# A change to a kernel

A Trainium2 kernel in Tile for eight cores. Each change is traced through the code before it is run; then its result is given, and at the end why.

## The inputs

From the reference program:

~~~python
D_MODEL = 1024
BATCH = 1
SEQ = 512
DEPTH = 1
GRID_W = 64
HEAD_DIM = 64
N_Q_HEADS = 8
N_KV_HEADS = 2
Q_PER_KV = N_Q_HEADS // N_KV_HEADS
ATTN_WIDTH = N_Q_HEADS * HEAD_DIM
KV_WIDTH = N_KV_HEADS * HEAD_DIM
Q_BLOCK = 128
ROPE_THETA = 10000.0
AXIAL_DIM = HEAD_DIM // 2
SSD_D_INNER = D_MODEL
SSD_HEADDIM = 64
SSD_HEADS = SSD_D_INNER // SSD_HEADDIM
SSD_GROUPS = 2
SSD_HEADS_PER_GROUP = SSD_HEADS // SSD_GROUPS
SSD_STATE = 128
CONV_K = 5
CHUNK = 128
CONV_CH = SSD_D_INNER + 2 * SSD_GROUPS * SSD_STATE
N_BRANCH = 2
D_FF = ((8 * D_MODEL // 3 + 255) // 256) * 256
EPS = 1e-6
IN_SPLITS = (ATTN_WIDTH, KV_WIDTH, KV_WIDTH, SSD_D_INNER, CONV_CH, 2 * SSD_HEADS, N_BRANCH * D_MODEL)
D_IN_PROJ = sum(IN_SPLITS)
kernel_name = "hybrid_gqa_ssd_gated_sandwich_block"
_drawn_inputs = setup_float32
def setup_float32(seed: int = 0) -> dict:
    key = jax.random.key(0)
    ks = jax.random.split(key, 24)
    L = DEPTH
    nrm = lambda k, shape, fan_in: jax.random.normal(k, shape, jnp.float32) * fan_in ** -0.5
    gain = lambda k, shape: 1.0 + 0.05 * jax.random.normal(k, shape, jnp.float32)
    dt0 = jnp.exp(jax.random.uniform(ks[6], (2, L, SSD_HEADS), jnp.float32, math.log(1e-3), math.log(1e-1)))
    dt_bias = dt0 + jnp.log(-jnp.expm1(-dt0))
    a_log = jnp.log(jax.random.uniform(ks[7], (2, L, SSD_HEADS), jnp.float32, 1.0, 16.0))
    return {
        "x": jax.random.normal(ks[0], (BATCH, SEQ, D_MODEL), jnp.float32),
        "w_in": nrm(ks[1], (L, D_MODEL, D_IN_PROJ), D_MODEL),
        "q_norm": gain(ks[2], (L, HEAD_DIM)),
        "k_norm": gain(ks[3], (L, HEAD_DIM)),
        "conv_w": nrm(ks[4], (L, CONV_K, CONV_CH), CONV_K),
        "conv_b": 0.02 * jax.random.normal(ks[5], (L, CONV_CH), jnp.float32),
        "dt_bias_f": dt_bias[0],
        "dt_bias_b": dt_bias[1],
        "a_log_f": a_log[0],
        "a_log_b": a_log[1],
        "d_skip": 1.0 + 0.1 * jax.random.normal(ks[8], (L, SSD_HEADS), jnp.float32),
        "ssd_norm": gain(ks[9], (L, SSD_D_INNER)),
        "w_attn_proj": nrm(ks[10], (L, ATTN_WIDTH, D_MODEL), ATTN_WIDTH),
        "w_ssd_proj": nrm(ks[11], (L, SSD_D_INNER, D_MODEL), SSD_D_INNER),
        "w_out": nrm(ks[12], (L, D_MODEL, D_MODEL), D_MODEL),
        "norm1_pre": gain(ks[13], (L, D_MODEL)),
        "norm1_post": gain(ks[14], (L, D_MODEL)),
        "norm2_pre": gain(ks[15], (L, D_MODEL)),
        "norm2_post": gain(ks[16], (L, D_MODEL)),
        "w_gate_up": nrm(ks[17], (L, D_MODEL, 2 * D_FF), D_MODEL),
        "w_down": nrm(ks[18], (L, D_FF, D_MODEL), D_FF),
    }
def setup_float32(seed=0):
    import zlib
    import numpy as np
    out = dict(_drawn_inputs(seed))
    spreads = {}
    factors = {'q_norm': 8.0, 'k_norm': 8.0, 'conv_b': 2.845}
    for name, (base, spread) in spreads.items():
        noise = np.random.default_rng([zlib.crc32(name.encode()), seed]).standard_normal(out[name].shape)
        drawn = base * np.exp(spread * noise) if base else spread * noise
        out[name] = __import__('jax').numpy.asarray(drawn.astype(out[name].dtype))
    for name, factor in factors.items():
        out[name] = (out[name] * factor).astype(out[name].dtype)
    return out
def setup_inputs():
    return {k: jnp.asarray(v).astype(jnp.bfloat16) for k, v in setup_float32(0).items()}
~~~

## The kernel

This version passes the check below. Parts that the changes do not touch are left out, as marked.

~~~python
import numpy as np
import ml_dtypes
import concourse.bass as bass
from concourse import mybir
F32 = mybir.dt.float32
BF = mybir.dt.bfloat16
ALU = mybir.AluOpType
ACT = mybir.ActivationFunctionType
AX = mybir.AxisListType
GROUPS = [list(range(8))]
EPS = 1e-6
def input_shard_spec():
    return {}
def _consts():
    p = np.arange(128)
    mf = (p[:, None] <= p[None, :]).astype(float)
    mb = (p[:, None] >= p[None, :]).astype(float)
    sel = np.zeros((128, 4, 128))
    for h in range(4):
        sel[h * 3:h * 3 + 3, h, :] = 1.0
    inv = 10000.0 ** (-np.arange(0, 32, 2, dtype=np.float32) / 32)
    ang = np.zeros((128, 4, 2, 16), np.float32)
# ... lines 23 to 30 left out
def kernel(tc, ins, outs):
    nc = tc.nc
    pe, dve, act, pool, sp = nc.tensor, nc.vector, nc.scalar, nc.gpsimd, nc.sync
# ... lines 34 to 41 left out
    with (tc.sbuf_pool(name="sb", bufs=1) as sb, tc.psum_pool(name="ps", bufs=8) as ps,
          tc.manual_schedule(engines={mybir.EngineType.Activation, mybir.EngineType.PE,
                                      mybir.EngineType.DVE, mybir.EngineType.Pool})):
        def T(shape, dt, name, tag=None):
            return sb.tile(shape, dt, name=name, tag=tag or name)
        def P(shape=(128, 512), dt=F32, tag="bank"):
            return ps.tile(list(shape), dt, name=tag, tag=tag, bufs=6 if tag == "bank" else 2)
        def A():
            return P(tag="acc")
        rga = T([128, 8, 64], BF, "rga")
        rgs = T([128, 8, 64], BF, "rgs")
        ry = T([128, 8, 64], BF, "ry")
        ra = T([128, 8, 64], BF, "ra")
        hall = [T([128, 8, 2, 64], BF, f"hall{j}") for j in range(4)]
        rpart = [T([128, 8, 2, 64], BF, f"rpart{j}") for j in range(4)]
        rout = T([128, 8, 512], BF, "rout")
        shared = [rga, rgs, ry, ra] + hall + rpart + [rout]
        def tmp(name):
            return sb.tile([128, 512], F32, name=name, tag="tmp", bufs=4)
        zero = T([128, 512], BF, "zero")
        dve.memset(zero[:], 0.0)
        def warm(n):
            b = P()
            for _ in range(n):
                pe.matmul(b[:], lhsT=zero[:, 0:128], rhs=zero[:], start=True, stop=True)
        xs = [T([128, 1024], BF, f"x{t}", f"big{t}") for t in range(4)]
        for t in range(4):
            sp.dma_start(out=xs[t][:], in_=x[t * 128:(t + 1) * 128, :])
        cb = T([128, 1280], BF, "cb")
        cf = T([128, 256], F32, "cf")
        pool.dma_start(out=cb[:, 0:256], in_=cb_d[:, 0:256])
        pr = T([64, 128], BF, "pr")
        prn = T([32, 128], BF, "prn")
        dve.memset(pr[32:64, :], 0.0)
        sp.dma_start(out=pr[0:8, :], in_=ins["norm1_pre"][0].rearrange("(a b) -> a b", b=128))
        gqk = T([128, 2, 64], BF, "gqk")
        pool.dma_start(out=gqk[:, 0, :], in_=ins["q_norm"][0].partition_broadcast(128))
        pool.dma_start(out=gqk[:, 1, :], in_=ins["k_norm"][0].partition_broadcast(128))
# ... lines 80 to 89 left out
        for h in range(2):
            pool.dma_start(out=dsk[h * 64:(h + 1) * 64, :],
                           in_=ins["d_skip"][0, bass.ds(pid * 2 + h, 1)].partition_broadcast(64))
        def wcols(tile, dst, off, n, eng=sp):
            eng.dma_start(out=tile[:, :, dst:dst + n],
                          in_=w_in[:, bass.ds(off, n)].rearrange("(k p) c -> p k c", p=128))
# ... lines 96 to 100 left out
        wga = T([128, 8, 128], BF, "wga")
# ... lines 102 to 124 left out
        xo = T([64, 1024], BF, "xo")
# ... lines 126 to 128 left out
        sp.dma_start(out=wsp[:], in_=ins["w_ssd_proj"][0].rearrange("(k p) c -> p k c", p=128))
        sp.dma_start(out=xo[:], in_=x[bass.ds(pid * 64, 64), :])
        sp.dma_start(out=wo[:], in_=ins["w_out"][0].rearrange("(k p) c -> p k c", p=128))
        wgu = ins["w_gate_up"][0]
        sp.dma_start(out=wg[:], in_=wgu[:, bass.ds(pid * 352, 352)].rearrange("(k p) c -> p k c", p=128))
        sp.dma_start(out=wu[:], in_=wgu[:, bass.ds(2816 + pid * 352, 352)].rearrange("(k p) c -> p k c", p=128))
        wdn = ins["w_down"][0]
        sp.dma_start(out=wd[:, 0:2, :], in_=wdn[bass.ds(pid * 352, 256), :].rearrange("(k p) c -> p k c", p=128))
        sp.dma_start(out=wd[0:96, 2, :], in_=wdn[bass.ds(pid * 352 + 256, 96), :])
        ident, ones, triF, triB, bigF, bigB = (cb[:, i * 128:(i + 1) * 128] for i in range(6))
        sel = cb[0:12, 768:1280].rearrange("p (h m) -> p h m", h=4)
        cosv, sinv = (cf[:, 128 * i:128 + 128 * i].rearrange("p (b a i) -> p b a i", b=4, a=2)
                      for i in range(2))
        epst = T([128, 1], F32, "epst")
        dve.memset(epst[:], EPS)
        LNEXP, SILU, EXP = "natural_log_exp_and_others", "silu_and_others", "exp_and_others"
        def rsqrt(dst, src, scale, n):
            v = sb.tile([128, 64], F32, name="rsq", tag="rsq", bufs=4)
            act.activation(v[:, 0:n], src, ACT.Ln, scale=scale, bias=epst[:])
            act.activation(dst, v[:, 0:n], ACT.Exp, scale=-0.5)
# ... lines 149 to 163 left out
        sst = T([128, 4], F32, "sst")
        rst = T([128, 4], F32, "rst")
        drs = T([128, 4, 128], BF, "drs")
        warm(12)
        def squares(t):
            scr = tmp("scr")[:].bitcast(BF)
            act.activation(scr[:, 0:512], xs[t][:, 0:512], ACT.Square, accum_out=ssq[:, t, 0:1])
            dve.scalar_tensor_tensor(scr[:, 512:1024], xs[t][:, 512:1024], 1.0, xs[t][:, 512:1024],
                                     ALU.mult, ALU.mult, accum_out=ssq[:, t, 1:2])
        def scales(p):
            q = slice(2 * p, 2 * p + 2)
            dve.tensor_tensor(sst[:, q], ssq[:, q, 0], ssq[:, q, 1], ALU.add)
            rsqrt(rst[:, q], sst[:, q], 1.0 / 1024, 2)
        def diags(p):
            for t in (2 * p, 2 * p + 1):
                dve.tensor_scalar(drs[:, t, :], ident, rst[:, t:t + 1], None, ALU.mult)
        squares(0)
        squares(1)
        scales(0)
        squares(2)
        diags(0)
        g1 = T([128, 8], F32, "g1")
        tp = P((128, 8), BF)
        pe.transpose(tp[:], pr[0:8, :], ident[0:8, 0:8])
        dve.tensor_copy(g1[:], tp[:])
        squares(3)
        xT = T([128, 8, 512], BF, "xT")
        xb = [P() if k < 6 else A() for k in range(8)]
        def flip_x(p):
            for k in range(8):
                for t in (2 * p, 2 * p + 1):
                    pe.matmul(xb[k][:, t * 128:(t + 1) * 128], lhsT=xs[t][:, k * 128:(k + 1) * 128], rhs=drs[:, t, :],
                              start=True, stop=True)
        def evac_x(p, ks):
            n = slice(256 * p, 256 * p + 256)
            for k in ks:
                if k % 2 == 0:
                    dve.tensor_scalar(xT[:, k, n], xb[k][:, n], g1[:, k:k + 1], None, ALU.mult)
                else:
                    act.activation(xT[:, k, n], xb[k][:, n], ACT.Copy, scale=g1[:, k:k + 1])
        flip_x(0)
        evac_x(0, range(4))
        scales(1)
        evac_x(0, (5, 7))
        diags(1)
        flip_x(1)
        evac_x(0, (4, 6))
        evac_x(1, range(8))
        act.activation(ea[:], p4[:, 1, :], ACT.Exp)
        dskf = T([128, 1], F32, "dskf")
        pool.tensor_copy(dskf[:], dsk[:])
        prT = T([128, 64], F32, "prT")
        tp = P((128, 64), BF)
        pe.transpose(tp[:], pr[:], ident[0:64, 0:64])
        dve.tensor_copy(prT[:, 40:60], tp[:, 40:60])
        v1 = T([128, 4, 64], BF, "v1")
        dtr = T([128, 4, 4], F32, "dtr")
        stk = T([128, 4, 384], BF, "stk")
        qb = []
        for hb in range(2):
# ... lines 224 to 230 left out
        H = []
        for hb in range(2):
            v = qb[hb]
            bs = slice(2 * hb, 2 * hb + 2)
            sq = T([128, 2, 2, 64], F32, f"sq{hb}")
            qkv = v[:, :, 0:128].rearrange("p b (j d) -> p b j d", j=2)
            act.activation(sq[:], qkv, ACT.Square)
            act.activation(v1[:, bs, :], v[:, :, 128:192], ACT.Copy)
            t1 = T([128, 2, 2, 64], F32, f"qc{hb}")
            t2 = T([128, 2, 128], F32, f"qs{hb}")
            dve.tensor_tensor(t1[:], qkv, cosg[:, bs], ALU.mult)
# ... lines 242 to 244 left out
                dve.tensor_tensor(ov[:, :, :, h, :], rv[:, :, :, 1 - h, :], gv[:, :, :, h, :], ALU.mult)
            dve.tensor_tensor(dtr[:, bs, :], v[:, :, 192:196], p4[:, 0:1, :].broadcast_to([128, 2, 4]), ALU.add)
            H.append((bs, sq, t1, t2, ov))
        dt = T([128, 4, 4], F32, "dt")
        dta = T([128, 4, 4], F32, "dta")
        R_ = []
        for hb in range(2):
# ... lines 252 to 263 left out
        for hb in range(2):
# ... lines 265 to 273 left out
        for sv, qf in H:
            dve.tensor_tensor(sv[:, :, :, 1, :], qf[:], sv[:, :, :, 0, :], ALU.subtract)
        def proj(w):
            b = P()
            for k in range(8):
                pe.matmul(b[:], lhsT=w[:, k, :], rhs=xT[:, k, :], start=(k == 0), stop=(k == 7))
            return b
# ... lines 281 to 286 left out
        def convproj(j):
            b = proj((wx, wB, wC)[j])
            u = T([128, 516], BF, f"u{'xBC'[j]}")
            pool.memset(u[:, 0:2], 0.0)
            pool.memset(u[:, 514:516], 0.0)
            if j == 1:
                dve.tensor_copy(u[:, 2:514], b[:])
            else:
                act.activation(u[:, 2:514], b[:], ACT.Copy)
            us.append(u)
        def split3(src, nm):
            a3 = T([128, 4, 4, 3], BF, nm)
            r = [src] + [T([128, 4, 4], F32, f"{nm}r{i}") for i in range(2)]
            for i in range(3):
                dve.tensor_copy(a3[:, :, :, i], r[i][:])
                if i < 2:
                    dve.tensor_tensor(r[i + 1][:], r[i][:], a3[:, :, :, i], ALU.subtract)
            return a3
# ... lines 305 to 314 left out
        QQ = T([128, 512], BF, "QQ")
        KK = T([128, 512], BF, "KK")
        QL = T([64, 512], BF, "QL")
# ... lines 318 to 320 left out
        convproj(2)
        d3 = split3(adt, "d3")
        apos = T([128, 4, 4], F32, "apos")
        R = T([12, 512], BF, "R")
        abig = [T([128, 4, 128], F32, f"abig{c}", ["wx", "cosg", "sing", None][c]) for c in range(4)]
        def cumsums():
            cs = P()
            csv = cs[:, 0:48].rearrange("p (b h c) -> p b h c", b=4, h=4)
            for d, tri in ((0, triF), (1, triB)):
                h = slice(2 * d, 2 * d + 2)
                pe.matmul(csv[:, :, h, :], lhsT=tri, rhs=d3[:, :, h, :], start=True, stop=False)
                for j in range(1, 4) if d else range(3):
                    o_, n = (slice(0, j), j) if d else (slice(j + 1, 4), 3 - j)
                    pe.matmul(csv[:, o_, h, :], lhsT=ones, rhs=d3[:, j:j + 1, h, :].broadcast_to([128, n, 2, 3]),
                              start=False, stop=(j == 2 + d))
            dve.tensor_reduce(apos[:], csv, AX.X, ALU.add)
            for c in (2, 0, 3, 1):
                pool.tensor_tensor(abig[c][:], (bigB if c >= 2 else bigF).unsqueeze(1).broadcast_to([128, 4, 128]),
                                   apos[:, :, c].unsqueeze(2).broadcast_to([128, 4, 128]), ALU.subtract)
            return split3(apos, "a3")
        def rows(a3):
            rT = P((12, 512), BF)
            for b in range(4):
                pe.transpose(rT[:, b * 128:(b + 1) * 128], a3[:, b, :, :].rearrange("p h s -> p (h s)"), ident)
            dve.tensor_copy(R[:], rT[:])
# ... lines 346 to 348 left out
        ptT = [None] * 4
        def score(b):
            n = slice(b * 128, b * 128 + 128)
            s = P()
            pe.matmul(s[:], lhsT=QQ[:, n], rhs=KK[:], start=True, stop=False)
            pe.matmul(s[:], lhsT=QL[:, n], rhs=KK[0:64, :], start=False, stop=True)
            negm = T([128, 1], F32, f"negm{b}")
            dve.tensor_reduce(negm[:], s[:], AX.X, ALU.max, negate=True)
            pb = T([128, 512], BF, f"pb{b}")
            psum = T([128, 1], F32, f"psum{b}")
            act.activation(pb[:], s[:], ACT.Exp, bias=negm[:], accum_out=psum[:])
            pbs[b] = pb, psum
        def soft(b):
            pb, psum = pbs[b]
            dve.reciprocal(psum[:], psum[:])
            dve.tensor_scalar(pb[:], pb[:], psum[:], None, ALU.mult)
        def flip(b):
            pt_ = P((128, 512), BF)
            for c in range(4):
                pe.transpose(pt_[:, c * 128:(c + 1) * 128], pbs[b][0][:, c * 128:(c + 1) * 128], ident)
            pT = T([128, 512], BF, f"pT{b}")
            dve.tensor_copy(pT[:], pt_[:])
            ptT[b] = pT
        def pv(b):
            for c in range(4):
                pe.matmul(o[0:64, b * 128:b * 128 + 128], lhsT=v1[:, c, :], rhs=ptT[b][:, c * 128:(c + 1) * 128],
                          start=(c == 0), stop=(c == 3))
        def convmm(j):
            c = P()
            for tap in range(5):
                pe.matmul(c[:], lhsT=diag[:, j * 5 + tap, :], rhs=us[j][:, tap:tap + 512],
                          start=(tap == 0), stop=(tap == 4))
            cps[j] = c
        def convact(j):
            s = T([128, 512], BF, f"s{'xBC'[j]}")
            act.activation(s[:], cps[j][:], ACT.Silu, bias=prT[:, 57 + j:58 + j])
            conv[j] = s
        with tc.collective(replica_groups=GROUPS, shared_outs=[t[:] for t in shared], sems=14) as cc:
            A2A = "R P S F -> S P R F"
            score(0)
            score(1)
            convmm(1)
            a3 = cumsums()
            score(2)
            soft(0)
            score(3)
            soft(1)
            rows(a3)
            convmm(2)
            o = A()
            flip(0)
            act.preload_act_table_set(SILU)
# ... lines 401 to 410 left out
            pv(1)
            def decay(h):
                banks = []
                for d in (1, 0):
                    c = 2 * d + h
                    al = P()
                    pe.matmul(al[:], lhsT=sel[:, c, :], rhs=R[:], start=True, stop=True)
                    df = tmp("df")
                    dve.tensor_tensor(df[:], al[:], abig[c][:].rearrange("p b l -> p (b l)"), ALU.add)
                    banks.append((al, df))
                return banks
            CBs = []
            for b in range(4):
                s = P()
                pe.matmul(s[:], lhsT=conv[1][:, b * 128:(b + 1) * 128], rhs=conv[2][:], start=True, stop=True)
# ... lines 426 to 429 left out
                    dve.tensor_copy(t[:], s[:])
                CBs.append(t)
            flip(3)
            xcT = conv[0]
            xp = P((128, 512), BF)
            for b in range(4):
                pe.transpose(xp[:, b * 128:(b + 1) * 128], xcT[:, b * 128:(b + 1) * 128], ident)
            pv(2)
            banks0 = decay(0)
            xd = []
            for d in range(2):
                t = T([128, 4, 2, 64], BF, f"xd{d}")
                dve.tensor_tensor(t[:], xp[:].rearrange("p (b h f) -> p b h f", b=4, h=2),
                                  dt[:, :, 2 * d:2 * d + 2].unsqueeze(3).broadcast_to([128, 4, 2, 64]), ALU.mult)
                xd.append(t)
            banks1 = decay(1)
            pv(3)
            y = A()
            pe.matmul(y[:], lhsT=ddsk[:], rhs=xcT[:], start=True, stop=False)
            def decays(h, banks, E):
                (bb, db), (bf, df) = banks
                for b in range(4):
                    n = 128 * b
                    e = E[:, 640 * b:640 * b + 640]
                    if b > 0:
                        act.activation(e[:, 0:n], bb[:, 0:n], ACT.Exp, scale=-1.0, bias=apos[:, b, 2 + h:3 + h])
                    if b < 3:
                        act.activation(e[:, n + 256:640], bf[:, n + 128:512], ACT.Exp, scale=-1.0,
                                       bias=apos[:, b, h:h + 1])
                    if b == 1:
                        for d, bk in ((0, db), (1, df)):
                            act.activation(E[:].rearrange("p (b f) -> p b f", b=4)[:, :, 128 * d:128 * d + 128],
                                           bk[:].rearrange("p (b l) -> p b l", b=4), ACT.Exp, scale=-1.0)
            def mix(h, E):
                for b in range(4):
                    n = 128 * b
                    e = E[:, 640 * b:640 * b + 640]
                    m = sb.tile([128, 640], BF, name="m", tag="m", bufs=4)
                    dve.tensor_tensor(m[:, 0:n + 128], e[:, 0:n + 128], CBs[b][:, 0:n + 128], ALU.mult)
                    dve.tensor_tensor(m[:, n + 128:640], e[:, n + 128:640], CBs[b][:, n:512], ALU.mult)
                    pe.matmul(y[64 * h:64 * h + 64, n:512], lhsT=xd[0][:, b, h, :], rhs=m[:, n + 128:640],
                              start=False, stop=False)
                    pe.matmul(y[64 * h:64 * h + 64, 0:n + 128], lhsT=xd[1][:, b, h, :], rhs=m[:, 0:n + 128],
                              start=False, stop=(b == 3))
            def gate_act(i, b, dst):
                th = T([128, 512], BF, f"th{i}")
                act.activation(th[:], b[:], ACT.Tanh, scale=0.5)
                g = T([128, 8, 64], BF, f"g{i}")
                dve.tensor_scalar(g[:].rearrange("p s f -> p (s f)"), th[:], 0.5, 0.5, ALU.mult, ALU.add)
                inc = cc.remote_dma_broadcast_einops(dst[:], g[:], remote_sem=cc.sems[i], rearrange=A2A)
                cc.wait_inc(cc.sems[i], inc, acquire=[dst[:]])
            E0, E1 = (T([128, 3072], BF, f"E{h}") for h in range(2))
            decays(0, banks0, E0)
            zb = proj(wz)
            def wide(t):
                return t[:].rearrange("p s f -> p (s f)")
            xoT = T([128, 8, 64], BF, "xoT", "pT1")
            tp = P((128, 512), BF)
            for k in range(8):
                pe.transpose(tp[:, k * 64:(k + 1) * 64], xo[:, k * 128:(k + 1) * 128], ident[0:64, 0:64])
            act.activation(wide(xoT), tp[:], ACT.Copy)
            gT = T([128, 32], F32, "gT")
            gTb = T([128, 32], BF, "gTb")
            tp = P((128, 32), BF)
            pe.transpose(tp[:], prn[:], ident[0:32, 0:32])
            dve.tensor_copy(gT[:], tp[:])
            dve.tensor_copy(gTb[:], tp[:])
            ao = T([64, 8, 64], BF, "ao")
            act.activation(ao[:].rearrange("p s f -> p (s f)"), o[0:64, :], ACT.Copy)
            inc = sum(cc.remote_dma_broadcast_einops(ra[64 * j:64 * j + 64], ao[:], remote_sem=cc.sems[2],
                                                     rearrange=A2A) for j in range(2))
            cc.wait_inc(cc.sems[2], inc, acquire=[ra[:]])
            ga_ = proj(wga)
            mix(0, E0)
            decays(1, banks1, E1)
            tz = T([128, 512], BF, "tz")
            sz = T([128, 512], BF, "sz")
            act.activation(tz[:], zb[:], ACT.Tanh, scale=0.5)
            dve.scalar_tensor_tensor(sz[:], tz[:], 1.0, zb[:], ALU.add, ALU.mult)
            gate_act(0, ga_, rga)
            gs_ = proj(wgs)
            mix(1, E1)
            gate_act(1, gs_, rgs)
            aps = [None, None]
            def attn_proj():
                aps[:] = [P(), P()]
                for c in range(4):
                    for k in range(8):
                        for h in range(2):
                            p_ = slice(64 * h, 64 * h + 64)
                            pe.matmul(aps[h][:, c * 64:(c + 1) * 64], lhsT=wap[p_, k, c * 128:c * 128 + 128],
                                      rhs=ra[p_, k, :], start=(k == 0), stop=(k == 7))
            yz = T([128, 8, 64], BF, "yz", "pb3")
            dve.scalar_tensor_tensor(yz[:].rearrange("p s f -> p (s f)"), y[:], 0.5, sz[:], ALU.mult, ALU.mult)
            attn_proj()
            act.preload_act_table_set(LNEXP)
            inc = cc.remote_dma_broadcast_einops(ry[:], yz[:], remote_sem=cc.sems[3], rearrange=A2A)
            cc.wait_inc(cc.sems[3], inc, acquire=[ry[:]])
            def rsums(b, src, k):
                pe.matmul(b[:, 0:64], lhsT=ones, rhs=src[:, k, :], start=(k == 0), stop=(k == 7))
            def rstd_of(b, nm):
                rb = T([128, 64], BF, f"rstdb{nm}")
                rsqrt(rb[:], b[:, 0:64], 1.0 / 1024, 64)
                return rb[:].unsqueeze(1)
            def gain(c, h, src=None):
                c = c - 8 + 4 * h
                return (src or gT)[:, c:c + 4].unsqueeze(2).broadcast_to([128, 4, 64])
            def bank4(b):
                return b[:, 0:256].rearrange("p (s f) -> p s f", s=4)
            def bank3(b):
                return b[:].rearrange("p (s f) -> p s f", s=8)
            def half_(t, h):
                return t[:, 4 * h:4 * h + 4, :]
            def project(w, rhs, h, b=None, cs=range(4)):
                b = b or P()
                for c in cs:
                    for k in range(8):
                        pe.matmul(b[:, c * 64:(c + 1) * 64], lhsT=w[:, k, (4 * h + c) * 128:(4 * h + c) * 128 + 128],
                                  rhs=rhs[:, k, :], start=(k == 0), stop=(k == 7))
                return b
# ... lines 550 to 596 left out
                dve.tensor_tensor(half_(xg, h), half_(x1, h), gain(16, h), ALU.mult)
            warm(5)
            rr = rstd_of(b, "2").broadcast_to([128, 2, 64])
            h2 = [T([128, 2, 64], BF, f"h2{j}") for j in range(4)]
            for j in range(4):
                dve.tensor_tensor(h2[j][:], xg[:, 2 * j:2 * j + 2, :], rr, ALU.mult)
                inc = cc.remote_dma_broadcast_einops(
                    hall[j][:].rearrange("p r k f -> p r (k f)"), h2[j][:].rearrange("p k f -> p (k f)"),
                    remote_sem=cc.sems[4 + j], repeat="R P F -> S P R F")
                cc.wait_inc(cc.sems[4 + j], inc, acquire=[hall[j][:]])
            act.preload_act_table_set(SILU)
            gu = [P() for _ in range(6)]
            def gate_up(k, m):
                n = 128 if m < 2 else 96
                for q, w in ((0, wg), (3, wu)):
                    pe.matmul(gu[q + m][0:n, :], lhsT=w[:, k, m * 128:m * 128 + n], rhs=hall[k // 2][:, :, k % 2, :],
                              start=(k == 0), stop=(k == 7))
# ... lines 614 to 622 left out
                act.activation(sg[0:n, :], gu[m][0:n, :], ACT.Silu)
                dve.tensor_tensor(fa[0:n, m, :], gu[3 + m][0:n, :], sg[0:n, :], ALU.mult)
            act.preload_act_table_set(LNEXP)
            pt = [T([128, 8, 2, 64], BF, f"pt{j}", f"big{j}") for j in range(4)]
            def down(bk, c, m):
                n = 128 if m < 2 else 96
                pe.matmul(bk[:], lhsT=wd[0:n, m, c * 128:(c + 1) * 128], rhs=fa[0:n, m, :],
                          start=(m == 0), stop=(m == 2))
            dbs = [A(), A()] + [P() for _ in range(6)]
            order = ([(c, m) for m in range(2) for c in range(2)] + [(2, 0), (3, 0), (0, 2), (1, 2), (2, 1), (3, 1), (2, 2), (3, 2)]
                     + [(c, m) for c in range(4, 8) for m in range(3)])
            for c, m in order:
                down(dbs[c], c, m)
                if m < 2:
                    continue
                dst = pt[c // 2][:, :, c % 2, :]
                if c % 2 == 0:
                    act.activation(dst, bank3(dbs[c]), ACT.Copy)
                else:
                    dve.tensor_copy(dst, bank3(dbs[c]))
                    j = c // 2
                    inc = cc.remote_dma_broadcast_einops(
                        rpart[j][:].rearrange("p r k f -> p r (k f)"), pt[j][:].rearrange("p s k f -> p s (k f)"),
                        remote_sem=cc.sems[8 + j], rearrange=A2A)
                    cc.wait_inc(cc.sems[8 + j], inc, acquire=[rpart[j][:]])
            s3 = T([128, 8, 64], BF, "s3", "qf1")
            fg = tmp("fg")[:].rearrange("p (s f) -> p s f", s=8)
            oT = T([128, 8, 64], BF, "oT", "sq0")
            b = A()
            for j in range(4):
                f = P((128, 128))
                n = slice(0, 128)
                for r in range(8):
                    pe.matmul(f[:, n], lhsT=ident, rhs=rpart[j][:, r, :, :].rearrange("p k f -> p (k f)"),
                              start=(r == 0), stop=(r == 7))
                act.activation(s3[:, 2 * j:2 * j + 2, :].rearrange("p s f -> p (s f)"), f[:, n], ACT.Square)
                dve.tensor_tensor(fg[:, 2 * j:2 * j + 2, :], f[:, n].rearrange("p (s f) -> p s f", s=2),
                                  gT[:, 16 + 2 * j:18 + 2 * j].unsqueeze(2).broadcast_to([128, 2, 64]), ALU.mult)
                for k in (2 * j, 2 * j + 1):
                    rsums(b, s3, k)
            rr = rstd_of(b, "3").broadcast_to(B4)
            for h in range(2):
                dve.tensor_tensor(half_(fg, h), half_(fg, h), rr, ALU.mult)
                dve.tensor_tensor(half_(oT, h), half_(fg, h), half_(x1, h), ALU.add)
            fo = T([128, 512], BF, "fo", "pT2")
            tp = P((128, 512), BF)
            for j in range(2):
                h = slice(64 * j, 64 * j + 64)
                for k in range(4):
                    pe.transpose(tp[h, k * 128:(k + 1) * 128], oT[:, j * 4 + k, :], ident)
                if j == 0:
                    act.activation(fo[h, :], tp[h, :], ACT.Copy)
                else:
                    dve.tensor_copy(fo[h, :], tp[h, :])
                inc = cc.remote_dma_broadcast_einops(rout[h], fo[h, :], remote_sem=cc.sems[12 + j],
                                                     repeat="R P F -> S P R F")
                cc.wait_inc(cc.sems[12 + j], inc, acquire=[rout[h]])
                sp.dma_start(out=out[:, j * 512:(j + 1) * 512].rearrange("(r p) f -> p r f", p=64), in_=rout[h])
~~~

## The check

Each version is built for the chip and then run in the instruction-level simulator with its race detector on. The run must end, and the outputs must be finite and agree with the reference within bounds. A version can fail by a data race, a semaphore race, a deadlock, NaN or inf, wrong values, a read of memory that it has not written, or a refusal by the build. The simulator fills memory that was never written with NaN and refuses most reads of bytes that still belong to an earlier tile. Tile gives a tile its slot at its first write; tiles of one tag take their slots in the order in which the code first writes them, while other ready work may be reordered; a deadlock over slots is found when the kernel is built.

## Change 1, to the kernel above

~~~diff
--- before.py
+++ after.py
@@ -53,9 +53,9 @@
         ry = T([128, 8, 64], BF, "ry")
         ra = T([128, 8, 64], BF, "ra")
         hall = [T([128, 8, 2, 64], BF, f"hall{j}") for j in range(4)]
-        rpart = [T([128, 8, 2, 64], BF, f"rpart{j}") for j in range(4)]
-        rout = T([128, 8, 512], BF, "rout")
-        shared = [rga, rgs, ry, ra] + hall + rpart + [rout]
+        rpart = [T([128, 8, 2 if j < 3 else 1, 64], BF, f"rpart{j}") for j in range(5)]
+        rout = [T([128, 8, 256], BF, f"rout{j}") for j in range(2)]
+        shared = [rga, rgs, ry, ra] + hall + rpart + rout
         def tmp(name):
             return sb.tile([128, 512], F32, name=name, tag="tmp", bufs=4)
         zero = T([128, 512], BF, "zero")
@@ -64,16 +64,17 @@
             b = P()
             for _ in range(n):
                 pe.matmul(b[:], lhsT=zero[:, 0:128], rhs=zero[:], start=True, stop=True)
+        pr = T([64, 128], BF, "pr")
+        prn = T([32, 128], BF, "prn")
+        dve.memset(pr[32:64, :], 0.0)
         xs = [T([128, 1024], BF, f"x{t}", f"big{t}") for t in range(4)]
         for t in range(4):
             sp.dma_start(out=xs[t][:], in_=x[t * 128:(t + 1) * 128, :])
+            if t == 0:
+                sp.dma_start(out=pr[0:8, :], in_=ins["norm1_pre"][0].rearrange("(a b) -> a b", b=128))
         cb = T([128, 1280], BF, "cb")
         cf = T([128, 256], F32, "cf")
         pool.dma_start(out=cb[:, 0:256], in_=cb_d[:, 0:256])
-        pr = T([64, 128], BF, "pr")
-        prn = T([32, 128], BF, "prn")
-        dve.memset(pr[32:64, :], 0.0)
-        sp.dma_start(out=pr[0:8, :], in_=ins["norm1_pre"][0].rearrange("(a b) -> a b", b=128))
         gqk = T([128, 2, 64], BF, "gqk")
         pool.dma_start(out=gqk[:, 0, :], in_=ins["q_norm"][0].partition_broadcast(128))
         pool.dma_start(out=gqk[:, 1, :], in_=ins["k_norm"][0].partition_broadcast(128))
@@ -135,6 +136,10 @@
         wdn = ins["w_down"][0]
         sp.dma_start(out=wd[:, 0:2, :], in_=wdn[bass.ds(pid * 352, 256), :].rearrange("(k p) c -> p k c", p=128))
         sp.dma_start(out=wd[0:96, 2, :], in_=wdn[bass.ds(pid * 352 + 256, 96), :])
+        gpost = T([128, 512], BF, "gpost")
+        for h in range(2):
+            sp.dma_start(out=gpost[64 * h:64 * h + 64, :],
+                         in_=ins["norm2_post"][0][512 * h:512 * h + 512].partition_broadcast(64))
         ident, ones, triF, triB, bigF, bigB = (cb[:, i * 128:(i + 1) * 128] for i in range(6))
         sel = cb[0:12, 768:1280].rearrange("p (h m) -> p h m", h=4)
         cosv, sinv = (cf[:, 128 * i:128 + 128 * i].rearrange("p (b a i) -> p b a i", b=4, a=2)
@@ -164,7 +169,7 @@
         sst = T([128, 4], F32, "sst")
         rst = T([128, 4], F32, "rst")
         drs = T([128, 4, 128], BF, "drs")
-        warm(12)
+        warm(10)
         def squares(t):
             scr = tmp("scr")[:].bitcast(BF)
             act.activation(scr[:, 0:512], xs[t][:, 0:512], ACT.Square, accum_out=ssq[:, t, 0:1])
@@ -202,12 +207,11 @@
                 else:
                     act.activation(xT[:, k, n], xb[k][:, n], ACT.Copy, scale=g1[:, k:k + 1])
         flip_x(0)
+        scales(1)
         evac_x(0, range(4))
-        scales(1)
-        evac_x(0, (5, 7))
         diags(1)
+        evac_x(0, range(4, 8))
         flip_x(1)
-        evac_x(0, (4, 6))
         evac_x(1, range(8))
         act.activation(ea[:], p4[:, 1, :], ACT.Exp)
         dskf = T([128, 1], F32, "dskf")
@@ -235,7 +239,6 @@
             sq = T([128, 2, 2, 64], F32, f"sq{hb}")
             qkv = v[:, :, 0:128].rearrange("p b (j d) -> p b j d", j=2)
             act.activation(sq[:], qkv, ACT.Square)
-            act.activation(v1[:, bs, :], v[:, :, 128:192], ACT.Copy)
             t1 = T([128, 2, 2, 64], F32, f"qc{hb}")
             t2 = T([128, 2, 128], F32, f"qs{hb}")
             dve.tensor_tensor(t1[:], qkv, cosg[:, bs], ALU.mult)
@@ -245,6 +248,8 @@
                 dve.tensor_tensor(ov[:, :, :, h, :], rv[:, :, :, 1 - h, :], gv[:, :, :, h, :], ALU.mult)
             dve.tensor_tensor(dtr[:, bs, :], v[:, :, 192:196], p4[:, 0:1, :].broadcast_to([128, 2, 4]), ALU.add)
             H.append((bs, sq, t1, t2, ov))
+        for hb in range(2):
+            act.activation(v1[:, 2 * hb:2 * hb + 2, :], qb[hb][:, :, 128:192], ACT.Copy)
         dt = T([128, 4, 4], F32, "dt")
         dta = T([128, 4, 4], F32, "dta")
         R_ = []
@@ -321,6 +326,10 @@
         convproj(2)
         d3 = split3(adt, "d3")
         apos = T([128, 4, 4], F32, "apos")
+        adts = T([128, 4, 4], F32, "adts")
+        lndt = T([128, 4, 4], F32, "lndt")
+        dve.tensor_scalar(lndt[:], dt[:], 1e-37, None, ALU.max)
+        act.activation(lndt[:], lndt[:], ACT.Ln)
         R = T([12, 512], BF, "R")
         abig = [T([128, 4, 128], F32, f"abig{c}", ["wx", "cosg", "sing", None][c]) for c in range(4)]
         def cumsums():
@@ -334,9 +343,10 @@
                     pe.matmul(csv[:, o_, h, :], lhsT=ones, rhs=d3[:, j:j + 1, h, :].broadcast_to([128, n, 2, 3]),
                               start=False, stop=(j == 2 + d))
             dve.tensor_reduce(apos[:], csv, AX.X, ALU.add)
+            dve.tensor_tensor(adts[:], apos[:], lndt[:], ALU.add)
             for c in (2, 0, 3, 1):
                 pool.tensor_tensor(abig[c][:], (bigB if c >= 2 else bigF).unsqueeze(1).broadcast_to([128, 4, 128]),
-                                   apos[:, :, c].unsqueeze(2).broadcast_to([128, 4, 128]), ALU.subtract)
+                                   adts[:, :, c].unsqueeze(2).broadcast_to([128, 4, 128]), ALU.subtract)
             return split3(apos, "a3")
         def rows(a3):
             rT = P((12, 512), BF)
@@ -383,18 +393,18 @@
             s = T([128, 512], BF, f"s{'xBC'[j]}")
             act.activation(s[:], cps[j][:], ACT.Silu, bias=prT[:, 57 + j:58 + j])
             conv[j] = s
-        with tc.collective(replica_groups=GROUPS, shared_outs=[t[:] for t in shared], sems=14) as cc:
+        with tc.collective(replica_groups=GROUPS, shared_outs=[t[:] for t in shared], sems=15) as cc:
             A2A = "R P S F -> S P R F"
             score(0)
             score(1)
+            score(2)
+            score(3)
             convmm(1)
+            soft(0)
             a3 = cumsums()
-            score(2)
-            soft(0)
-            score(3)
             soft(1)
+            convmm(2)
             rows(a3)
-            convmm(2)
             o = A()
             flip(0)
             act.preload_act_table_set(SILU)
@@ -419,6 +429,7 @@
                     dve.tensor_tensor(df[:], al[:], abig[c][:].rearrange("p b l -> p (b l)"), ALU.add)
                     banks.append((al, df))
                 return banks
+            banks0 = decay(0)
             CBs = []
             for b in range(4):
                 s = P()
@@ -430,46 +441,42 @@
                     dve.tensor_copy(t[:], s[:])
                 CBs.append(t)
             flip(3)
+            pv(2)
             xcT = conv[0]
             xp = P((128, 512), BF)
             for b in range(4):
                 pe.transpose(xp[:, b * 128:(b + 1) * 128], xcT[:, b * 128:(b + 1) * 128], ident)
-            pv(2)
-            banks0 = decay(0)
-            xd = []
-            for d in range(2):
-                t = T([128, 4, 2, 64], BF, f"xd{d}")
-                dve.tensor_tensor(t[:], xp[:].rearrange("p (b h f) -> p b h f", b=4, h=2),
-                                  dt[:, :, 2 * d:2 * d + 2].unsqueeze(3).broadcast_to([128, 4, 2, 64]), ALU.mult)
-                xd.append(t)
+            xd = T([128, 512], BF, "xd")
+            dve.tensor_copy(xd[:], xp[:])
             banks1 = decay(1)
             pv(3)
             y = A()
             pe.matmul(y[:], lhsT=ddsk[:], rhs=xcT[:], start=True, stop=False)
             def decays(h, banks, E):
                 (bb, db), (bf, df) = banks
+                ef = T([128, 512], BF, f"ef{h}", f"pb{h}")
+                dg = E[:].rearrange("p (b f) -> p b f", b=4)[:, :, 0:128]
+                def diagonal():
+                    act.activation(dg, db[:].rearrange("p (b l) -> p b l", b=4), ACT.Exp, scale=-1.0)
+                    act.activation(ef[:], df[:], ACT.Exp, scale=-1.0)
+                    dve.tensor_tensor(dg, dg, ef[:].rearrange("p (b l) -> p b l", b=4), ALU.add)
+                if h:
+                    diagonal()
                 for b in range(4):
                     n = 128 * b
-                    e = E[:, 640 * b:640 * b + 640]
+                    e = E[:, 512 * b:512 * b + 512]
                     if b > 0:
-                        act.activation(e[:, 0:n], bb[:, 0:n], ACT.Exp, scale=-1.0, bias=apos[:, b, 2 + h:3 + h])
+                        act.activation(e[:, 0:n], bb[:, 0:n], ACT.Exp, scale=-1.0, bias=adts[:, b, 2 + h:3 + h])
                     if b < 3:
-                        act.activation(e[:, n + 256:640], bf[:, n + 128:512], ACT.Exp, scale=-1.0,
-                                       bias=apos[:, b, h:h + 1])
-                    if b == 1:
-                        for d, bk in ((0, db), (1, df)):
-                            act.activation(E[:].rearrange("p (b f) -> p b f", b=4)[:, :, 128 * d:128 * d + 128],
-                                           bk[:].rearrange("p (b l) -> p b l", b=4), ACT.Exp, scale=-1.0)
+                        act.activation(e[:, n + 128:512], bf[:, n + 128:512], ACT.Exp, scale=-1.0,
+                                       bias=adts[:, b, h:h + 1])
+                    if b == 1 and not h:
+                        diagonal()
             def mix(h, E):
                 for b in range(4):
-                    n = 128 * b
-                    e = E[:, 640 * b:640 * b + 640]
-                    m = sb.tile([128, 640], BF, name="m", tag="m", bufs=4)
-                    dve.tensor_tensor(m[:, 0:n + 128], e[:, 0:n + 128], CBs[b][:, 0:n + 128], ALU.mult)
-                    dve.tensor_tensor(m[:, n + 128:640], e[:, n + 128:640], CBs[b][:, n:512], ALU.mult)
-                    pe.matmul(y[64 * h:64 * h + 64, n:512], lhsT=xd[0][:, b, h, :], rhs=m[:, n + 128:640],
-                              start=False, stop=False)
-                    pe.matmul(y[64 * h:64 * h + 64, 0:n + 128], lhsT=xd[1][:, b, h, :], rhs=m[:, 0:n + 128],
+                    m = sb.tile([128, 512], BF, name="m", tag="m", bufs=4)
+                    dve.tensor_tensor(m[:], E[:, 512 * b:512 * b + 512], CBs[b][:], ALU.mult)
+                    pe.matmul(y[64 * h:64 * h + 64, :], lhsT=xd[:, b * 128 + h * 64:b * 128 + h * 64 + 64], rhs=m[:],
                               start=False, stop=(b == 3))
             def gate_act(i, b, dst):
                 th = T([128, 512], BF, f"th{i}")
@@ -478,38 +485,36 @@
                 dve.tensor_scalar(g[:].rearrange("p s f -> p (s f)"), th[:], 0.5, 0.5, ALU.mult, ALU.add)
                 inc = cc.remote_dma_broadcast_einops(dst[:], g[:], remote_sem=cc.sems[i], rearrange=A2A)
                 cc.wait_inc(cc.sems[i], inc, acquire=[dst[:]])
-            E0, E1 = (T([128, 3072], BF, f"E{h}") for h in range(2))
+            E0, E1 = (T([128, 2560], BF, f"E{h}") for h in range(2))
             decays(0, banks0, E0)
             zb = proj(wz)
-            def wide(t):
-                return t[:].rearrange("p s f -> p (s f)")
-            xoT = T([128, 8, 64], BF, "xoT", "pT1")
-            tp = P((128, 512), BF)
-            for k in range(8):
-                pe.transpose(tp[:, k * 64:(k + 1) * 64], xo[:, k * 128:(k + 1) * 128], ident[0:64, 0:64])
-            act.activation(wide(xoT), tp[:], ACT.Copy)
-            gT = T([128, 32], F32, "gT")
-            gTb = T([128, 32], BF, "gTb")
-            tp = P((128, 32), BF)
-            pe.transpose(tp[:], prn[:], ident[0:32, 0:32])
-            dve.tensor_copy(gT[:], tp[:])
-            dve.tensor_copy(gTb[:], tp[:])
             ao = T([64, 8, 64], BF, "ao")
             act.activation(ao[:].rearrange("p s f -> p (s f)"), o[0:64, :], ACT.Copy)
             inc = sum(cc.remote_dma_broadcast_einops(ra[64 * j:64 * j + 64], ao[:], remote_sem=cc.sems[2],
                                                      rearrange=A2A) for j in range(2))
             cc.wait_inc(cc.sems[2], inc, acquire=[ra[:]])
-            ga_ = proj(wga)
-            mix(0, E0)
-            decays(1, banks1, E1)
             tz = T([128, 512], BF, "tz")
             sz = T([128, 512], BF, "sz")
             act.activation(tz[:], zb[:], ACT.Tanh, scale=0.5)
+            def wide(t):
+                return t[:].rearrange("p s f -> p (s f)")
+            xoT = T([128, 8, 64], BF, "xoT", "pT1")
+            tpx = P((128, 512), BF)
+            for k in range(8):
+                pe.transpose(tpx[:, k * 64:(k + 1) * 64], xo[:, k * 128:(k + 1) * 128], ident[0:64, 0:64])
+            gT = T([128, 32], F32, "gT")
+            gTb = T([128, 32], BF, "gTb")
+            tpg = P((128, 32), BF)
+            pe.transpose(tpg[:], prn[:], ident[0:32, 0:32])
+            mix(0, E0)
             dve.scalar_tensor_tensor(sz[:], tz[:], 1.0, zb[:], ALU.add, ALU.mult)
-            gate_act(0, ga_, rga)
+            dve.tensor_copy(wide(xoT), tpx[:])
+            dve.tensor_copy(gT[:], tpg[:])
+            dve.tensor_copy(gTb[:], tpg[:])
+            ga_ = proj(wga)
+            decays(1, banks1, E1)
             gs_ = proj(wgs)
             mix(1, E1)
-            gate_act(1, gs_, rgs)
             aps = [None, None]
             def attn_proj():
                 aps[:] = [P(), P()]
@@ -521,10 +526,12 @@
                                       rhs=ra[p_, k, :], start=(k == 0), stop=(k == 7))
             yz = T([128, 8, 64], BF, "yz", "pb3")
             dve.scalar_tensor_tensor(yz[:].rearrange("p s f -> p (s f)"), y[:], 0.5, sz[:], ALU.mult, ALU.mult)
+            inc = cc.remote_dma_broadcast_einops(ry[:], yz[:], remote_sem=cc.sems[3], rearrange=A2A)
+            cc.wait_inc(cc.sems[3], inc, acquire=[ry[:]])
+            gate_act(0, ga_, rga)
+            gate_act(1, gs_, rgs)
             attn_proj()
             act.preload_act_table_set(LNEXP)
-            inc = cc.remote_dma_broadcast_einops(ry[:], yz[:], remote_sem=cc.sems[3], rearrange=A2A)
-            cc.wait_inc(cc.sems[3], inc, acquire=[ry[:]])
             def rsums(b, src, k):
                 pe.matmul(b[:, 0:64], lhsT=ones, rhs=src[:, k, :], start=(k == 0), stop=(k == 7))
             def rstd_of(b, nm):
@@ -597,6 +604,13 @@
                 dve.tensor_tensor(half_(xg, h), half_(x1, h), gain(16, h), ALU.mult)
             warm(5)
             rr = rstd_of(b, "2").broadcast_to([128, 2, 64])
+            fold = T([128, 128], F32, "fold")
+            pool.tensor_copy(fold[:], ident)
+            id32 = T([128, 128], F32, "id32")
+            pool.tensor_copy(id32[:], ident)
+            for h in range(2):
+                q = slice(64 * h, 64 * h + 64)
+                pool.tensor_copy(fold[q, 64 - 64 * h:128 - 64 * h], ident[q, q])
             h2 = [T([128, 2, 64], BF, f"h2{j}") for j in range(4)]
             for j in range(4):
                 dve.tensor_tensor(h2[j][:], xg[:, 2 * j:2 * j + 2, :], rr, ALU.mult)
@@ -604,6 +618,12 @@
                     hall[j][:].rearrange("p r k f -> p r (k f)"), h2[j][:].rearrange("p k f -> p (k f)"),
                     remote_sem=cc.sems[4 + j], repeat="R P F -> S P R F")
                 cc.wait_inc(cc.sems[4 + j], inc, acquire=[hall[j][:]])
+            x1t = T([128, 512], F32, "x1t", "abig3")
+            xb_ = A()
+            for c in range(8):
+                q = slice(64 * (c // 4), 64 * (c // 4) + 64)
+                pe.matmul(xb_[q, (c % 4) * 128:(c % 4) * 128 + 128], lhsT=x1[:, c, :], rhs=id32[:], start=True, stop=True)
+            dve.tensor_copy(x1t[:], xb_[:])
             act.preload_act_table_set(SILU)
             gu = [P() for _ in range(6)]
             def gate_up(k, m):
@@ -623,58 +643,65 @@
                 act.activation(sg[0:n, :], gu[m][0:n, :], ACT.Silu)
                 dve.tensor_tensor(fa[0:n, m, :], gu[3 + m][0:n, :], sg[0:n, :], ALU.mult)
             act.preload_act_table_set(LNEXP)
-            pt = [T([128, 8, 2, 64], BF, f"pt{j}", f"big{j}") for j in range(4)]
+            pt = [T([128, 8, 2, 64], BF, f"pt{j}", f"big{j}") for j in range(3)]
+            pt += [T([128, 8, 1, 64], BF, f"pt{j}", ["th0", "th1"][j - 3]) for j in (3, 4)]
             def down(bk, c, m):
                 n = 128 if m < 2 else 96
                 pe.matmul(bk[:], lhsT=wd[0:n, m, c * 128:(c + 1) * 128], rhs=fa[0:n, m, :],
                           start=(m == 0), stop=(m == 2))
             dbs = [A(), A()] + [P() for _ in range(6)]
-            order = ([(c, m) for m in range(2) for c in range(2)] + [(2, 0), (3, 0), (0, 2), (1, 2), (2, 1), (3, 1), (2, 2), (3, 2)]
-                     + [(c, m) for c in range(4, 8) for m in range(3)])
+            pieces = [(0, 4), (1, 5), (2, 6), (3,), (7,)]
+            cs_ = [c for p in pieces for c in p]
+            order = ([(0, 0), (4, 0), (0, 1), (4, 1), (1, 0), (5, 0), (0, 2), (4, 2), (1, 1), (5, 1), (1, 2), (5, 2)]
+                     + [(c, m) for c in cs_[4:] for m in range(3)])
+            bank_of = dict(zip(cs_, dbs))
             for c, m in order:
-                down(dbs[c], c, m)
+                down(bank_of[c], c, m)
                 if m < 2:
                     continue
-                dst = pt[c // 2][:, :, c % 2, :]
-                if c % 2 == 0:
-                    act.activation(dst, bank3(dbs[c]), ACT.Copy)
+                j = next(j for j, p in enumerate(pieces) if c in p)
+                i = pieces[j].index(c)
+                dst = pt[j][:, :, i, :]
+                if cs_.index(c) % 2 == 0:
+                    act.activation(dst, bank3(bank_of[c]), ACT.Copy)
                 else:
-                    dve.tensor_copy(dst, bank3(dbs[c]))
-                    j = c // 2
+                    dve.tensor_copy(dst, bank3(bank_of[c]))
+                if i == len(pieces[j]) - 1:
                     inc = cc.remote_dma_broadcast_einops(
                         rpart[j][:].rearrange("p r k f -> p r (k f)"), pt[j][:].rearrange("p s k f -> p s (k f)"),
                         remote_sem=cc.sems[8 + j], rearrange=A2A)
                     cc.wait_inc(cc.sems[8 + j], inc, acquire=[rpart[j][:]])
-            s3 = T([128, 8, 64], BF, "s3", "qf1")
-            fg = tmp("fg")[:].rearrange("p (s f) -> p s f", s=8)
-            oT = T([128, 8, 64], BF, "oT", "sq0")
-            b = A()
-            for j in range(4):
-                f = P((128, 128))
-                n = slice(0, 128)
-                for r in range(8):
-                    pe.matmul(f[:, n], lhsT=ident, rhs=rpart[j][:, r, :, :].rearrange("p k f -> p (k f)"),
-                              start=(r == 0), stop=(r == 7))
-                act.activation(s3[:, 2 * j:2 * j + 2, :].rearrange("p s f -> p (s f)"), f[:, n], ACT.Square)
-                dve.tensor_tensor(fg[:, 2 * j:2 * j + 2, :], f[:, n].rearrange("p (s f) -> p s f", s=2),
-                                  gT[:, 16 + 2 * j:18 + 2 * j].unsqueeze(2).broadcast_to([128, 2, 64]), ALU.mult)
-                for k in (2 * j, 2 * j + 1):
-                    rsums(b, s3, k)
-            rr = rstd_of(b, "3").broadcast_to(B4)
-            for h in range(2):
-                dve.tensor_tensor(half_(fg, h), half_(fg, h), rr, ALU.mult)
-                dve.tensor_tensor(half_(oT, h), half_(fg, h), half_(x1, h), ALU.add)
+            ssp = T([128, 4], F32, "ssp")
+            dead = T([128, 512], BF, "dead", "qf1")
+            fg = tmp("fg")
+            tot = A()
+            col = [None] * 4
+            for j, p in enumerate(pieces):
+                for i, c in enumerate(p):
+                    q = slice(64 * (c // 4), 64 * (c // 4) + 64)
+                    n = slice((c % 4) * 128, (c % 4) * 128 + 128)
+                    f = col[c % 4] = col[c % 4] or P((128, 128))
+                    for r in range(8):
+                        pe.matmul(f[q, :], lhsT=rpart[j][:, r, i, :], rhs=ident, start=(r == 0), stop=(r == 7))
+                if j == 3:
+                    continue
+                k = min(j, 3)
+                n = slice(k * 128, k * 128 + 128)
+                act.activation(dead[:, n], col[k][:], ACT.Square, accum_out=ssp[:, k:k + 1])
+                dve.tensor_tensor(fg[:, n], col[k][:], gpost[:, n], ALU.mult)
+                if k:
+                    pe.matmul(tot[:, 0:1], lhsT=fold[:], rhs=ssp[:, k - 1:k], start=(k == 1), stop=False)
+            pe.matmul(tot[:, 0:1], lhsT=fold[:], rhs=ssp[:, 3:4], start=False, stop=True)
+            rr = T([128, 1], F32, "rrf")
+            rsqrt(rr[:], tot[:, 0:1], 1.0 / 1024, 1)
             fo = T([128, 512], BF, "fo", "pT2")
-            tp = P((128, 512), BF)
             for j in range(2):
-                h = slice(64 * j, 64 * j + 64)
-                for k in range(4):
-                    pe.transpose(tp[h, k * 128:(k + 1) * 128], oT[:, j * 4 + k, :], ident)
-                if j == 0:
-                    act.activation(fo[h, :], tp[h, :], ACT.Copy)
-                else:
-                    dve.tensor_copy(fo[h, :], tp[h, :])
-                inc = cc.remote_dma_broadcast_einops(rout[h], fo[h, :], remote_sem=cc.sems[12 + j],
+                n = slice(256 * j, 256 * j + 256)
+                dve.scalar_tensor_tensor(fo[:, n], fg[:, n], rr[:], x1t[:, n], ALU.mult, ALU.add)
+                inc = cc.remote_dma_broadcast_einops(rout[j][:], fo[:, n], remote_sem=cc.sems[13 + j],
                                                      repeat="R P F -> S P R F")
-                cc.wait_inc(cc.sems[12 + j], inc, acquire=[rout[h]])
-                sp.dma_start(out=out[:, j * 512:(j + 1) * 512].rearrange("(r p) f -> p r f", p=64), in_=rout[h])
+                cc.wait_inc(cc.sems[13 + j], inc, acquire=[rout[j][:]])
+                for h in range(2):
+                    (sp if h == 0 else act).dma_start(
+                        out=out[:, 512 * h + 256 * j:512 * h + 256 * j + 256].rearrange("(r p) f -> p r f", p=64),
+                        in_=rout[j][64 * h:64 * h + 64])
~~~

### Trace

1. Hunks in order:
   - `rpart` becomes five tiles (three of k=2, two of k=1). `rout` becomes two [128,8,256] tiles.
   - The `pr` allocation and DMA move up. `gpost` is added. `warm(12)` becomes `warm(10)`.
   - `scales(1)`, `diags(1)` and `evac_x` are reordered. The `v1` copies move after the H loop.
   - `adts` and `lndt` are added, and `abig` is built from `adts`.
   - Scores are grouped and `sems=15`. `decay(0)` moves before the CB loop.
   - `xd` becomes one unscaled tile. `E` is 512 columns per block, and `ef` takes tags pb0/pb1.
   - The tail of the SSD part is reordered, and the `ry` send precedes the gates.
   - `fold`, `id32`, `x1t` and `xb_` are added. The `down` order, `pieces`, and `pt3`/`pt4` on th0/th1 are new.
   - The final norm is token-major, with two output sends on sems 13 and 14.

2. Shared tiles. `rpart` is 3×2048+2×1024 = 8192 B per partition, and `rout` is 2×4096 = 8192 B, both as before. Semaphores run 0, 1, 2, 3, 4–7, 8–12 (`8 + j`, j to 4) and 13–14, which is fifteen distinct indices below `sems=15`. No two shared tiles share an index.

3. Start-up. `pr[0:8]` is loaded before `pe.transpose(tp[:], pr[0:8, :], ...)`; the memset still covers rows 32:64. `scales(1)` reads `ssq` of t=2,3, written by `squares(2)` and `squares(3)`, both earlier. `flip_x(0)` fills six bank tiles and two acc tiles. The warm tile and the g1 transpose tile release without later PE work. Now all of `evac_x(0)` precedes `flip_x(1)`, whose start clears bits but not data, as the Trainium skill's PSUM page states. No unread value is lost.

4. `v1` reads `qb[hb][:, :, 128:192]`, the same bytes as `v` had; hb=0 fills blocks 0:2 and hb=1 fills 2:4. Its first reader is `pv`. The `qb` banks live slightly longer, but the release waits only on ScalarE. Lines 252 to 273 are left out; nothing printed there is assumed.

5. Does folding ln(dt) keep the algebra? Formerly the weight was exp(apos−al) times `dt`. Now `abig` = big − apos − ln dt, so exp(−(al+abig)) = dt·exp(apos−al−big). Off the diagonal, the bias `adts[:, b, c]` supplies the same factor. `dt` and `apos` both index [block, 2d+h]; the old `xd[d]` used `dt[:, :, 2d:2d+2]`. The row transpose still takes split `apos`, so dt is counted once. The 1e-37 floor keeps Ln finite. The identity holds.

6. `E` coverage. With f=640 the diagonal view starts at 640b = 512b+128b, which is `e[:, n:n+128]`. For b=0, the diagonal covers 0:128 and forward 128:512. For b=2, backward is 0:256, diagonal 256:384, forward 384:512. For b=3, backward is 0:384 and diagonal 384:512. Every column `mix` reads is written; the tail 2048:2560 is never read. The diagonal sums both directions, replacing two matmuls on the same x. `xd[:, b*128+64h : +64]` is the (b,h,f) slice. The last stop is at b=3.

7. Can `ef0`, `ef1` wait on `pb0`, `pb1` for ever? Last readers of those are the `flip(0)` and `flip(1)` transposes. `flip(0)` is printed and `pv(1)` requires `flip(1)` to have come, so both precede `decays` on PE. The 1024 B sizes agree.

8. Bank slots around the scores: s0–s3, c1 and cs make six. The four s tiles free after Exp, cs after the reduce; neither needs later PE work. Convolution banks then wait for `convact`, partly in left-out lines, but `conv[1]`, `conv[2]` and `conv[0]` are consumed from here on.

9. Bank slots around decay: `banks0` holds two, CB tiles cycle through the other four, `xp` is freed by `tensor_copy(xd)`, and `banks1` holds two more. Then zb makes five, tpx six, and tpg needs one freed. `decays(0)` on ScalarE frees `banks0` before the tz activation and needs only earlier PE work. `ga_` needs a slot too: zb, tpx and tpg are freed by DVE lines placed after mix(0)'s products, and those products need `E0` only. `gs_` follows in the same way, and `aps` after mix(1), when at most ga and gs still hold slots. The tmp tag holds four `df`, with four buffers. No cycle forms.

10. The sends reordered: `ry` goes out before `rga` and `rgs`, each on its own semaphore with its own acquire. `yz` needs y and sz, neither of which needs a gate. `xoT` on tag pT1 follows `pv(1)`; `gT` is filled before its printed readers.

11. `fold`: a copy of ident, then rows 0–63 get an identity at columns 64:128 and rows 64–127 at 0:64. Thus column p sums partitions p and p±64. Pool touches SBUF only. `xb_` multiplies x1 (128 channels × 64 tokens) by fp32 `id32`, giving tokens by channels; c=0 goes to partitions 0:64, c=7 to 64:128 columns 384:512. The dtype of `x1` lies in left-out lines, so operand matching cannot be checked here; a fp32 identity is consistent with a fp32 x1. `x1t` on abig3 is 2048 B, free after `decay(1)`.

12. acc slots: `xb_`, two dbs tiles, then `tot`. `xb_` frees by the DVE copy, and dbs[0] by an activation before tot. In `order`, acc tiles serve c=0,4; c=1,5 take banks freed by gu[0] and gu[3] once fa[:,0] is made. First writes run 1,5,2,6,3,7, equal to creation order in `bank_of`.

13. Pieces: c=0 at even rank uses ScalarE, c=4 uses VectorE and sends piece 0. Piece 3 is c=3 alone, sent after the ScalarE copy; piece 4 is c=7. `i == len-1` sends once each. pt3 and pt4 match the 1024 B of th0 and th1, whose reader is the gate tensor_scalar.

14. Final sum: `f[q, :]` groups for c and c+4 occupy different quadrants of one bank, so each start clears only its own half. For column 3, j=3 fills the low half and continues; j=4 fills the high half, k=3. `tot` adds ssp 0,1,2 at k=1,2,3 and ssp 3 last, with start only at k=1. `gpost` half h holds channels 512h onward, matching q. `rrf` and `x1t` follow the same layout. VectorE reads a single PSUM operand in the `fg` product.

15. Output: rout[j] half h, columns 256j, goes to out columns 512h+256j, rows (r p). All four cases tile 1024 columns. The act DMA waits behind the acquire, and no ScalarE activation needed by j=1 follows it, only the act DMA of j=1 itself. Space: E, m and xd shrink by about 4 KiB, against roughly 2.5 KiB gained.

16. Forecast: nothing traced fails. The riskiest new access is the one-bank `y` contraction over merged `E` with dt inside the exponent; `adts = apos + lndt` together with the full column cover in step 6 closes it. What remains is the unseen x1 dtype and the left-out lines.

Verdict before the run: it passes the check (chance of passing: 85 in 100).

### Result

The version passed the check.

## Why change 1 passed

A near version deadlocked:

~~~text
concourse.bass_interp.DeadlockException: Deadlock detected!
Tile bank_277 (needed by I-278, InstMatmult from kernel.py::207) is waiting for a slot of tag 'bank' (without tag= or offset=, a tile's tag is its name) of pool 'ps' (bufs=6); all of that tag's slots are held by bank_252, bank_253, bank_254, bank_255, bank_256, bank_257.
If the tiles on a line above must be live at the same time, raise bufs= for their tag or give some of them another tag.
Core 0, ins I-279, InstTensorCopy from kernel.py::208 deadlocked waiting for instruction I-278, InstMatmult from kernel.py::207 to complete in instruction I-279
[cut]
~~~

From that version to this one:

~~~diff
--- before.py
+++ after.py
@@ -65,14 +65,15 @@
             for _ in range(n):
                 pe.matmul(b[:], lhsT=zero[:, 0:128], rhs=zero[:], start=True, stop=True)
+        pr = T([64, 128], BF, "pr")
+        prn = T([32, 128], BF, "prn")
+        dve.memset(pr[32:64, :], 0.0)
         xs = [T([128, 1024], BF, f"x{t}", f"big{t}") for t in range(4)]
         for t in range(4):
             sp.dma_start(out=xs[t][:], in_=x[t * 128:(t + 1) * 128, :])
+            if t == 0:
+                sp.dma_start(out=pr[0:8, :], in_=ins["norm1_pre"][0].rearrange("(a b) -> a b", b=128))
         cb = T([128, 1280], BF, "cb")
         cf = T([128, 256], F32, "cf")
         pool.dma_start(out=cb[:, 0:256], in_=cb_d[:, 0:256])
-        pr = T([64, 128], BF, "pr")
-        prn = T([32, 128], BF, "prn")
-        dve.memset(pr[32:64, :], 0.0)
-        sp.dma_start(out=pr[0:8, :], in_=ins["norm1_pre"][0].rearrange("(a b) -> a b", b=128))
         gqk = T([128, 2, 64], BF, "gqk")
         pool.dma_start(out=gqk[:, 0, :], in_=ins["q_norm"][0].partition_broadcast(128))
@@ -187,4 +188,8 @@
         squares(2)
         diags(0)
+        g1 = T([128, 8], F32, "g1")
+        tp = P((128, 8), BF)
+        pe.transpose(tp[:], pr[0:8, :], ident[0:8, 0:8])
+        dve.tensor_copy(g1[:], tp[:])
         squares(3)
         xT = T([128, 8, 512], BF, "xT")
@@ -203,8 +208,4 @@
                     act.activation(xT[:, k, n], xb[k][:, n], ACT.Copy, scale=g1[:, k:k + 1])
         flip_x(0)
-        g1 = T([128, 8], F32, "g1")
-        tp = P((128, 8), BF)
-        pe.transpose(tp[:], pr[0:8, :], ident[0:8, 0:8])
-        dve.tensor_copy(g1[:], tp[:])
         scales(1)
         evac_x(0, range(4))
~~~

The place that could most easily break is the six-slot `bank` tag around `flip_x(0)`. `xb = [P() if k < 6 else A() for k in range(8)]` names six `bank` tiles, as many as the tag has slots, and `flip_x(0)` takes the slots by writing them first. They are released only after `evac_x(1, range(8))`, because `flip_x(1)` writes the other halves of the same tiles. `evac_x` reads `g1` as its scale, and `g1` comes from a transpose into a seventh `bank` tile.

The passing order places `pe.transpose(tp[:], pr[0:8, :], ident[0:8, 0:8])` and `dve.tensor_copy(g1[:], tp[:])` after `diags(0)`, before `flip_x(0)`. The small tile is then written, copied out and released before all six slots are held. The `pr[0:8]` load, queued right after the first x block, supplies it early.

The near version wrote that tile after `flip_x(0)`. Its message fits: `bank_277` waits while `bank_252` to `bank_257` hold every slot, and I-279, an InstTensorCopy, waits on I-278, an InstMatmult. By the header of the last hunk, lines 207 and 208 of the near version are the g1 transpose and the g1 copy. The evacuations need g1, g1 needs a slot, and the slots need the evacuations. The deciding rule, six slots freed only after the last use, comes from the code and the message.

The trace in hindsight. The forecast was right. Step 3 is the step that decided it, though thinly: "the g1 transpose tile release without later PE work" covers the tile, but the step never says that the transpose must precede the six `xb` tiles, nor that those wait on `g1`.

Step 12 holds: `dbs = [A(), A()] + ...` zipped with `cs_` gives 0 and 4 the acc tiles, so the first bank tiles go to 1 and 5, and "First writes run 1,5,2,6,3,7" recounts correctly.

Step 4 is false as written at "the release waits only on ScalarE": VectorE also reads the `qb` banks, for `t1` and `dtr`, so the release waits on both engines. The moved `v1` copies add only ScalarE work, so its conclusion stands. Step 9 is too narrow at "those products need `E0` only": they also read `CBs[b]`, which is made earlier, so no cycle follows.

Steps 8, 9 and 10 rest partly on left-out lines (`convact`, `pv(1)` region); step 11 leaves the dtype of `x1` open. The pass settles these for the simulator only; chip behaviour is not run.

To carry over. When a group of tiles fills every slot of a tag and its evacuation needs a value made through another tile of that tag, check that the other tile is written and read out before the group's first writes.
